# A change to a kernel

A Trainium2 kernel in raw Bass. Each change is traced through the code before it is run; then its result is given, and at the end why.

## The inputs

From the reference program:

~~~python
D_MODEL = 1024
BATCH = 1
SEQ = 1024
DEPTH = 2
N_A = DEPTH // 2
N_B = DEPTH - N_A
RET_HEADS = 4
RET_QK_DIM = D_MODEL // RET_HEADS
RET_V_DIM = 2 * D_MODEL // RET_HEADS
RET_CHUNK = 128
ROPE_BASE = 10000.0
RET_IN_WIDTH = 2 * RET_HEADS * RET_QK_DIM + 2 * RET_HEADS * RET_V_DIM
FOX_HEADS = 16
FOX_HEAD_DIM = D_MODEL // FOX_HEADS
Q_BLOCK = 128
FORGET_BIAS_CENTER = 2.0
D_FF = 4 * D_MODEL
EPS = 1e-6
MAX_POS_OFFSET = 4096
kernel_name = "yoco_retention_forgetting_attention_adaln"
_drawn_inputs = setup_inputs
def setup_inputs(seed: int = 0) -> dict:
    key = jax.random.key(seed)
    ks = jax.random.split(key, 24)
    f32 = jnp.float32
    D = D_MODEL
    def w(k, shape, fan_in, s=1.0):
        return jax.random.normal(k, shape, f32) * (s * fan_in ** -0.5)
    def gain(k, shape):
        return 1.0 + 0.02 * jax.random.normal(k, shape, f32)
    x = jax.random.normal(ks[0], (BATCH, SEQ, D), f32)
    c = jax.random.normal(ks[1], (BATCH, D), f32)
    offset = jax.random.randint(ks[2], (BATCH, 1), 0, MAX_POS_OFFSET, dtype=jnp.int32)
    positions = offset + jnp.arange(SEQ, dtype=jnp.int32)[None, :]
    return {
        "x": x,
        "c": c,
        "positions": positions,
        "norm_mix_gain": gain(ks[3], (DEPTH, D)),
        "norm_mlp_gain": gain(ks[4], (DEPTH, D)),
        "w_ada": w(ks[5], (DEPTH, D, 6 * D), D, 0.5),
        "b_ada": 0.02 * jax.random.normal(ks[6], (DEPTH, 6 * D), f32),
        "w_mlp_in": w(ks[7], (DEPTH, D, D_FF), D),
        "w_mlp_out": w(ks[8], (DEPTH, D_FF, D), D_FF),
        "ret_w_in": w(ks[9], (N_A, D, RET_IN_WIDTH), D),
        "ret_norm_gain": gain(ks[10], (N_A, RET_HEADS, RET_V_DIM)),
        "ret_w_out": w(ks[11], (N_A, RET_HEADS * RET_V_DIM, D), RET_HEADS * RET_V_DIM),
        "kv_norm_gain": gain(ks[12], (D,)),
        "kv_w_ada": w(ks[13], (D, 2 * D), D, 0.5),
        "kv_b_ada": 0.02 * jax.random.normal(ks[14], (2 * D,), f32),
        "kv_w": w(ks[15], (D, 2 * D + FOX_HEADS), D),
        "forget_bias": FORGET_BIAS_CENTER + 0.1 * jax.random.normal(ks[16], (FOX_HEADS,), f32),
        "k_norm_gain": gain(ks[17], (FOX_HEAD_DIM,)),
        "fox_w_in": w(ks[18], (N_B, D, 2 * D), D),
        "q_norm_gain": gain(ks[19], (N_B, FOX_HEAD_DIM)),
        "fox_w_out": w(ks[20], (N_B, D, D), D),
    }
def setup_inputs(seed=0):
    import zlib
    import numpy as np
    out = dict(_drawn_inputs(seed))
    spreads = {}
    factors = {'norm_mix_gain': 7.494,
     'norm_mlp_gain': 4.746,
     'ret_norm_gain': 8.0,
     'kv_norm_gain': 31.413,
     'kv_b_ada': 8.0,
     'forget_bias': 8.0,
     'k_norm_gain': 32.922,
     'q_norm_gain': 32.906}
    for name, (base, spread) in spreads.items():
        noise = np.random.default_rng([zlib.crc32(name.encode()), seed]).standard_normal(out[name].shape)
        drawn = base * np.exp(spread * noise) if base else spread * noise
        out[name] = __import__('jax').numpy.asarray(drawn.astype(out[name].dtype))
    for name, factor in factors.items():
        out[name] = (out[name] * factor).astype(out[name].dtype)
    return out
~~~

## The kernel

This version passes the check below. Parts that the changes do not touch are left out, as marked.

~~~python
from contextlib import ExitStack
import numpy as np
import concourse.bass as bass
from concourse import mybir
ALU = mybir.AluOpType
ACT = mybir.ActivationFunctionType
AX = mybir.AxisListType
F32 = mybir.dt.float32
F32R = mybir.dt.float32r
BF16 = mybir.dt.bfloat16
I32 = mybir.dt.int32
P = 128
D = 1024
S = 1024
KT = D // P
HALF = 512
D_FF = 4 * D
RET_HEADS = 4
RET_DK = D // RET_HEADS
RET_DV = 2 * D // RET_HEADS
VT = RET_DV // P
FOX_HEADS = 16
# ... lines 23 to 30 left out
W_FOX = 80
W_MLP1 = 84
A_QK, A_V, A_G, A_MLP0 = 8, 24, 40, 56
A_FK, A_FV, A_FF, A_FQ, A_OG, A_MLP1, A_OUT = 88, 96, 104, 105, 113, 121, 153
D_RET, D_MLP0, D_FOX, D_MLP1, D_END = 0, 32, 96, 112, 176
Z_RET, Z_MLP0, Z_FOX, Z_MLP1 = 0, 32, 64, 80
ZR_MLP1 = 64
E_QK, E_V, E_G, E_FK, E_FV, E_FQ, E_OG = 16, 80, 80, 144, 176, 176, 208
T_V, T_FK, T_FV, T_FQ = 16, 144, 144, 208
ADA0, ADA1, ADAKV = 0, 48, 96
class Tally:
    def __init__(self, sem):
        self.sem, self.n, self.run = sem, 0, 0
    def add(self, ins):
        ins.then_inc(self.sem, 1)
        self.n += 1
        return self.now()
    def now(self):
        return self.run + self.n
    def loop(self, i, per):
        self.start, self.per = self.n, per
        self.run = i * per
    def end(self, trips):
        assert self.n - self.start == self.per, (self.n - self.start, self.per)
        self.n = self.start + self.per * trips
        self.run = 0
def build(nc, x, vec_a, vec_b, forget_bias, positions, w_ada, kv_w_ada, w_mlp_in, w_mlp_out, ret_w_in,
          ret_w_out, kv_w, fox_w_in, fox_w_out, ret_decay, out):
    with ExitStack() as ctx:
        def sem(name):
            return ctx.enter_context(nc.semaphore(name))
# ... lines 62 to 72 left out
        (h_hi, h_lo), (rq, rk, rv, rg, rdec, rs), (fq, fk, fv, fog, pt1, probs_short), (out_stage,) = region(
            64 * 1024,
            [("h_hi", [P, KT, S], F32R), ("h_lo", [P, KT, S], F32R)],
            [("rq", [P, 2, S], F32), ("rk", [P, 2, S], F32), ("rv", [P, 8, RET_DV], F32),
             ("rg", [P, VT, S], F32), ("rdec", [P, S], F32), ("rs", [P, 2, HALF], F32)],
            [("fq", [P, 2, 2, S], F32), ("fk", [P, 2, 2, S], F32), ("fv", [P, 2, 8, P], F32),
             ("fog", [P, S], F32), ("pt1", [P, 8, HALF], F32), ("probs_short", [P, 2, HALF], F32)],
            [("out_stage", [P, 8, S], F32)])
        (z_hi, z_lo), (stage, cosT, sinT), (_, wf_hi, wf_lo) = region(
            32 * 1024,
            [("z_hi", [P, 4, S], F32R), ("z_lo", [P, 4, S], F32R)],
            [("stage", [P, 6, S], F32), ("cosT", [P, S], F32), ("sinT", [P, S], F32)],
            [("under_stage", [P, 6, S], F32), ("wf_hi", [P, KT, P], F32R), ("wf_lo", [P, KT, P], F32R)])
        w_raw = sb("w_raw", [P, 2, 2048])
        w_hi = sb("w_hi", [P, 2, 2048], F32R)
        w_lo = sb("w_lo", [P, 2, 2048], F32R)
        misc = sb("misc", [P, 5, S])
# ... lines 90 to 93 left out
        one_col = sb("one_col", [P, 1])
# ... lines 95 to 113 left out
        y_ret = misc[:, 0:2, :].rearrange("p a (b n) -> p (a b) n", n=HALF)
        y_sq = misc[:, 2, :].rearrange("p (b n) -> p b n", n=HALF)
# ... lines 116 to 121 left out
        MIX0_G, MLP_G, KV_G, RET_G, C_AT, KG, QG, FREQ = 0, 16, 32, 40, 56, 64, 65, 66
        ps = ctx.enter_context(nc.psum_tensor("ps", [P, 4, 2, HALF], F32))
        pair = [ps[:, b, :, :].rearrange("p a n -> p (a n)") for b in range(4)]
        bank = [ps[:, b // 2, b % 2, :] for b in range(8)]
        ada_ps = bank[6]
# ... lines 127 to 129 left out
        qk_s = scratch("qk_s", (16, P, S))
        g_s = scratch("g_s", (16, P, S))
        v_s = scratch("v_s", (S, 2 * D))
        fk_s = scratch("fk_s", (8, P, S))
        fq_s = scratch("fq_s", (8, P, S))
        og_s = scratch("og_s", (8, P, S))
        fv_s = scratch("fv_s", (S, D))
        fc_s = scratch("fc_s", (2, FOX_HEADS, 2, S))
        const_step, const_ready = sem("const_step"), sem("const_ready")
        small_loaded, pos_loaded, wf_loaded = sem("small_loaded"), sem("pos_loaded"), sem("wf_loaded")
        stage_dma = [sem(f"stage_dma{i}") for i in range(8)]
        w_loaded = [sem(f"w_loaded{i}") for i in range(2)]
        ada_loaded = [sem(f"ada_loaded{i}") for i in range(2)]
        hi_done, lo_done = sem("hi_done"), sem("lo_done")
        w_begun = sem("w_begun")
        a_full, a_free = sem("a_full"), sem("a_free")
        d_full, d_free = sem("d_full"), sem("d_free")
        sq_ready, sq_used, stat_full = sem("sq_ready"), sem("sq_used"), sem("stat_full")
# ... lines 148 to 154 stand in the diff
        rot_done = sem("rot_done")
        t_full, t_copied = sem("t_full"), sem("t_copied")
        hsq_ready, hsum_full = sem("hsq_ready"), sem("hsum_full")
# ... lines 158 to 170 stand in the diff
        logit_full, max_done, exp_done, inv_done, norm_done = (
            [sem(f"{length}_{what}") for length in ("short", "long")]
            for what in ("logit_full", "max_done", "exp_done", "inv_done", "norm_done"))
        pt_full, pt_copied = sem("pt_full"), sem("pt_copied")
        pv_full, pv_read = sem("pv_full"), sem("pv_read")
        out_done = sem("out_done")
        blocks = [(hf, b, max(P * b, HALF * hf), HALF * (hf + 1) - max(P * b, HALF * hf))
# ... lines 178 to 182 left out
        def logit_ps(n):
            return bank[6] if n % 2 == 0 else pair[n // 2 % 2]
        def pt_ps(n):
            return bank[5] if n % 2 == 0 else pair[2]
# ... lines 187 to 190 left out
        def in_part(t, slot, u, k):
            return t[:, slot, k * 256 + u * P:k * 256 + (u + 1) * P]
        def out_part(t, slot, m, k):
            return t[:, slot, k * 512 + m * P:k * 512 + (m + 1) * P]
# ... lines 195 to 202 left out
        def _(sp):
# ... lines 204 to 206 left out
            def load_pair(p, slot, src, first=False):
                if not first:
                    sp.wait_ge(lo_done, p - 1)
                dst = w_raw[:, slot, :].rearrange("p (k m) -> p k m", k=src.shape[1])
                sp.dma_start(dst, src).then_inc(w_loaded[slot], 16)
            def in_pair(w, col):
                return in_w(w)[:, :, bass.ds(col, 256)]
            def out_pair(w, row, j):
                rows = w[bass.ds(row, 512), :].rearrange("(k p) n -> p k n", p=P)
# ... lines 216 to 251 left out
            sp.dma_start(wf_raw[:], in_w(kv_w)[:, :, 2 * D:2 * D + FOX_HEADS]).then_inc(wf_loaded, 16)
# ... lines 253 to 265 left out
        def _(pool):
# ... lines 267 to 275 left out
            for t in range(8):
                pool.dma_start(xin[t], x[t * P:(t + 1) * P, :]).then_inc(stage_dma[t], 16)
# ... lines 278 to 282 left out
            def spill(slot, dst, waited, value):
                wait_run(waited, value)
                pool.dma_start(dst, stage[:, slot, :]).then_inc(stage_dma[slot], 16)
            def v_tiles(dst, unit):
                return dst.rearrange("(b p) n -> p b n", p=P)[:, :, bass.ds(unit * P, P)]
            def spill_v(slot, dst, value):
                wait_run(t_copied, value)
                pool.dma_start(dst, stage[:, slot, :].rearrange("p (b n) -> p b n", n=P))\
                    .then_inc(stage_dma[slot], 16)
            def sum_squares(a):
                for k in range(1, 6):
# ... lines 294 to 297 left out
                    nc.gpsimd.tensor_tensor(rstd[:], before, squared(a)[:, k % 2, :], ALU.add).then_inc(sq_used, 1)
            sum_squares(0)
            with pool.Fori(0, 4) as i:
                for j in range(4):
                    spill(j, qk_s[bass.ds(i * 4 + j, 1)].rearrange("a p n -> p (a n)"),
                          rot_done, i * 2 + (j // 2 + 1))
            with pool.Fori(0, 4) as i:
                for j in range(4):
                    spill_v(T_SLOT + j % 2, v_tiles(v_s, i * 4 + j), i * 4 + (j + 1))
            for j in range(4):
                pool.wait_ge(stage_dma[j], E_G)
            for j in range(2):
                pool.wait_ge(stage_dma[T_SLOT + j], T_FK)
            with pool.Fori(0, 4) as i:
                for j in range(4):
                    spill(j, g_s[bass.ds(i * 4 + j, 1)].rearrange("a p n -> p (a n)"),
# ... lines 314 to 327 stand in the diff
            load_head(0)
            for j in range(4):
                pool.wait_ge(stage_dma[j], E_FK)
            load_gate(0)
            with pool.Fori(1, RET_HEADS) as h:
                wait_run(att_done, h)
# ... lines 334 to 338 left out
            with pool.Fori(0, 2) as i:
                for j in range(4):
                    spill(j, fk_s[bass.ds(i * 4 + j, 1)].rearrange("a p n -> p (a n)"),
# ... lines 342 to 345 left out
            pool.wait_ge(f_cum, 2)
            for side, rows in enumerate(((0, 2), (2, 1))):
                for n, row in enumerate(rows):
                    pool.dma_start(fc_s[side, :, n, :], misc[0:FOX_HEADS, row, :]).then_inc(f_saved, 16)
            with pool.Fori(0, 2) as i:
                for j in range(4):
                    spill(j, fq_s[bass.ds(i * 4 + j, 1)].rearrange("a p n -> p (a n)"),
                          hn_done, i * 4 + (8 + j + 3))
            for j in range(4):
                pool.wait_ge(stage_dma[j], E_OG)
            with pool.Fori(0, 2) as i:
                for j in range(4):
                    spill(j, og_s[bass.ds(i * 4 + j, 1)].rearrange("a p n -> p (a n)"),
                          a_free, i * 4 + (A_OG + j + 1))
            for j in range(2):
                pool.wait_ge(stage_dma[T_SLOT + j], T_FQ)
# ... lines 362 to 377 stand in the diff
            load_fox(0, 0)
            load_fox(1, 1)
            for j in range(4):
                pool.wait_ge(stage_dma[j], E_OG + 32)
            load_og(0)
            with pool.Fori(0, 3) as i:
                for par in range(2):
                    wait_run(pv_read, i * 8 + (par * 4 + 6))
                    load_og(i + i + (par + 1))
                    wait_run(pv_full, i * 8 + (par * 4 + 4))
                    load_fox(i * 2 + (par + 2), par)
            pool.wait_ge(pv_read, 30)
            load_og(7)
# ... lines 391 to 397 stand in the diff
                    act.wait_ge(w_begun, p)
                nc.scalar.activation(w_hi[:, slot, :], w_raw[:, slot, :], ACT.Copy).then_inc(hi_done, 1)
            def squares(a, ready):
                for k in range(KT):
# ... lines 402 to 404 left out
                    nc.scalar.activation(squared(a)[:, k % 2, :], xT[:, k, :], ACT.Square)\
                      .then_inc(sq_ready, 1)
            def root(a):
                act.wait_ge(stat_full, a + 1)
# ... lines 409 to 415 stand in the diff
                    if k >= 2:
                        act.wait_ge(h_lo_done, 8 * b + k - 1)
                    nc.scalar.activation(stage[:, 2 + k % 2, :], stage[:, k % 2, :], ACT.Identity,
# ... lines 419 to 424 stand in the diff
                act.wait_ge(stage_dma[j], slot_free)
                nc.scalar.activation(stage[:, j, :], a_pair(job, j), func).then_inc(a_free, 1)
            def a_pair(job, j):
                base = job if isinstance(job, int) else job_parity
# ... lines 429 to 431 left out
            for f in range(KT):
                act.wait_ge(a_full, f + 1)
                nc.scalar.activation(xT[:, f, :], pair[f % 2], ACT.Copy).then_inc(a_free, 1)
            squares(0, lambda k: (a_free, k + 1))
            prep(0, 0, first=True)
            act.wait_ge(angle_ready, 2)
            nc.scalar.activation(sinT[:], sinT[:], ACT.Sin).then_inc(trig_done, 1)
            nc.scalar.activation(cosT[:], cosT[:], ACT.Sin, scale=-1.0, bias=float(np.pi / 2)).then_inc(trig_done, 1)
            root(0)
            h_high(0, ADA0)
            def in_phase(trips, w_base, a_base, slot_base, per_body, func=ACT.Copy, first=False):
                nonlocal job_parity
                job_parity = a_base
                with act.Fori(0, trips) as i:
                    for j in range(4):
                        if j % 2 == 0:
                            prep(i * 2 + (w_base + j // 2 + 1), (j // 2 + 1) % 2,
                                 first=False)
# ... lines 450 to 452 left out
            in_phase(4, W_V, A_V, E_V, 0)
            in_phase(4, W_G, A_G, E_G, 16, ACT.Silu)
            with act.Fori(0, RET_HEADS) as h:
                def y_out(hf):
# ... lines 457 to 469 stand in the diff
                    act.wait_ge(yvar_ready, h * 2 + (hf + 1))
                    nc.scalar.activation(rstd_ret, rstd_ret, ACT.Exp, scale=-0.5).then_inc(yrstd_done, 1)
                    for v in range(VT):
                        act.wait_ge(z_ready, h * 8 + (4 * hf + v + 1))
                        nc.scalar.activation(z_hi[:, v, hf * HALF:(hf + 1) * HALF], z_ret[:, v % 2, :], ACT.Copy)\
# ... lines 475 to 479 left out
            def mlp(trips, w_base, a_base, ready_base, last=False):
                def slice_(s, fin=False):
                    for j in range(4):
                        if j % 2 == 0:
                            prep(s * 4 + (w_base + j // 2 + 1), (j // 2 + 1) % 2)
                        act.wait_ge(a_full, s * 4 + (a_base + j + 1))
# ... lines 486 to 489 left out
                        nc.scalar.activation(z_hi[:, j, :], relu_out[:, j % 2, :], ACT.Square)\
                          .then_inc(z_hi_done, 1)
                    prep(s * 4 + (w_base + 3), 1)
# ... lines 493 to 502 left out
            def head_norm_phase(trips, w_base, a_base, slot_base, u_base):
                def evac_head(i, j):
                    act.wait_ge(a_full, i * 4 + (a_base + j + 1))
                    act.wait_ge(stage_dma[j], i * 16 + slot_base)
                    nc.scalar.activation(stage[:, j, :], pair[(a_base + j) % 2], ACT.Copy).then_inc(a_free, 1)
# ... lines 508 to 512 left out
                def head_root(i, j):
# ... lines 514 to 517 left out
                    nc.scalar.activation(t, t, ACT.Exp, scale=-0.5).then_inc(hrstd_done, 1)
                with act.Fori(0, trips) as i:
                    prep(i * 2 + (w_base + 1), 1)
# ... lines 521 to 523 left out
                    prep(i * 2 + (w_base + 2), 0)
# ... lines 525 to 532 left out
            squares(2, lambda k: (d_free, D_FOX - 8 + k + 2))
            root(2)
            h_high(2, ADAKV)
            head_norm_phase(2, W_FK, A_FK, E_FK, 0)
            in_phase(2, W_FV, A_FV, E_FV, 0)
            act.wait_ge(wf_zero, 2)
            act.wait_ge(wf_loaded, 16)
            nc.scalar.activation(wf_hi[:, :, 0:FOX_HEADS], wf_raw[:], ACT.Copy).then_inc(wf_hi_done, 1)
# ... lines 541 to 554 stand in the diff
            in_phase(2, W_OG, A_OG, E_OG, 16, ACT.Sigmoid)
            def pt_copy(pr16, n):
                blk = fox_steps[n][1]
                dst = (pt0, pt1)[blk // 4][:, 0:blk + 1, (blk % 4) * P:(blk % 4 + 1) * P]
                act.wait_ge(pt_full, pr16 + (n + 1))
                nc.scalar.activation(dst, pt_ps(n).rearrange("p (b n) -> p b n", n=P)[:, 0:blk + 1, :], ACT.Copy)\
                  .then_inc(pt_copied, 1)
            with act.Fori(0, 2) as g:
                with act.Fori(0, 2) as pp:
                    for par in range(2):
                        pr16 = g * 64 + pp * 32 + par * 16
                        def exps(n):
                            w = P * (fox_steps[n][1] + 1)
                            act.wait_ge(max_done[n % 2], g * 32 + pp * 16 + (par * 8 + n // 2 + 1))
                            nc.scalar.activation(probs(n)[:, 0:w], logit_ps(n)[:, 0:w], ACT.Exp,
# ... lines 570 to 580 left out
                        for hf in range(2):
                            act.wait_ge(pv_read, g * 16 + pp * 8 + (4 * par + hf + 5))
                            nc.scalar.activation(
                                z_hi[:, bass.ds(pp * 2 + par, 1), hf * HALF:(hf + 1) * HALF]
                                .rearrange("p a n -> p (a n)"),
                                y_fox[:, hf * HALF:(hf + 1) * HALF], ACT.Copy).then_inc(z_hi_done, 1)
# ... lines 587 to 592 left out
            for t in range(8):
                act.wait_ge(a_full, A_OUT + t + 1)
                nc.scalar.activation(out_stage[:, t, :], pair[(A_OUT + t) % 2], ACT.Copy).then_inc(a_free, 1)
        @block.vector
        def _(dve):
            step = Tally(dve_step)
            TT, TS, STT = nc.vector.tensor_tensor, nc.vector.tensor_scalar, nc.vector.scalar_tensor_tensor
            def chain(ins):
                step.add(ins)
                dve.wait_ge(dve_step, step.now())
            def prep(p, slot):
                dve.wait_ge(hi_done, p + 1)
                TT(w_lo[:, slot, :], w_raw[:, slot, :], w_hi[:, slot, :].bitcast(F32), ALU.subtract)\
                    .then_inc(lo_done, 1)
# ... lines 607 to 615 left out
            def ada_columns(chunk):
                dve.wait_ge(ada_ps_done, chunk + 1)
                cols = bass.ds(chunk * 8, 8)
                TT(ada[:, cols], ada_ps[:, 0:8], bias_a[:, cols], ALU.add).then_inc(ada_read, 1)
            def modulation(b, scale_at, gain_at):
                STT(out=mod[:, b, :], in0=ada[:, scale_at:scale_at + KT], scalar=1.0,
                    in1=vec[:, gain_at:gain_at + KT], op0=ALU.add, op1=ALU.mult).then_inc(mod_done, 1)
# ... lines 623 to 633 left out
            nc.vector.memset(one_col[:], 1.0).then_inc(d_free, 1)
# ... lines 635 to 641 left out
            nc.vector.tensor_copy(bias_a[:], bank[7][:, 0:112]).then_inc(vec_sb, 1)
            nc.vector.tensor_copy(vec[:], bank[7][:, 128:195]).then_inc(vec_sb, 1)
# ... lines 644 to 656 left out
            dve.wait_ge(a_full, 8)
# ... lines 658 to 679 left out
            def rotary(unit, j):
# ... lines 681 to 688 left out
                TT(x2, x2, t1, ALU.add).then_inc(rot_done, 1)
# ... lines 690 to 699 left out
            def v_copy(n, j, slot_free):
                dve.wait_ge(t_full, n + (j + 1))
                dve.wait_ge(stage_dma[T_SLOT + j % 2], slot_free)
# ... lines 703 to 719 left out
            def add_job(job, m, gate, src=None):
                dve.wait_ge(d_full, job + (m + 1))
                STT(out=xT[:, m, :], in0=pair[2 + m % 2] if src is None else src, scalar=ada[:, gate + m:gate + m + 1],
                    in1=xT[:, m, :], op0=ALU.mult, op1=ALU.add).then_inc(d_free, 1)
            dve.wait_ge(ada_read, 14)
            with dve.Fori(0, RET_HEADS) as h:
# ... lines 726 to 732 left out
                def z(hf, v):
                    cols = slice(hf * HALF, (hf + 1) * HALF)
                    if v == 0:
                        dve.wait_ge(ret_g_loaded, h * 16 + 16)
                    dve.wait_ge(y_copied, h * 8 + (4 * hf + v + 1))
                    if hf or v >= 2:
                        dve.wait_ge(z_lo_done, h * 8 + (4 * hf + v - 1))
                    STT(out=z_ret[:, v % 2, :], in0=y_ret[:, v, :], scalar=gain_now[:, v:v + 1],
                        in1=rg[:, v, cols], op0=ALU.mult, op1=ALU.mult).then_inc(y_used, 1)
# ... lines 742 to 744 left out
                def z_low(hf, v):
                    cols = slice(hf * HALF, (hf + 1) * HALF)
                    n = h * 8 + (4 * hf + v + 1)
                    dve.wait_ge(z_hi_done, n)
                    TT(z_lo[:, v, cols], z_ret[:, v % 2, :], z_hi[:, v, cols].bitcast(F32), ALU.subtract)\
                        .then_inc(z_lo_done, 1)
                def add_squares(hf, v):
                    dve.wait_ge(y_squared, h * 8 + (4 * hf + v + 1))
# ... lines 753 to 755 left out
                    TT(y_acc, before, y_sq[:, v % 2, :], ALU.add).then_inc(ysq_added, 1)
# ... lines 757 to 780 left out
            def mlp(trips, w_base, a_base, d_base, z_base, ready_base, gate, last=False):
                def slice_(s, fin=False):
                    def low(j):
                        dve.wait_ge(z_hi_done, s * 4 + (z_base + j + 1))
                        dve.wait_ge(z_ready, s * 4 + (ready_base + j + 1))
                        TT(z_lo[:, j, :], sq_out[:, j % 2, :], z_hi[:, j, :].bitcast(F32), ALU.subtract)\
                            .then_inc(z_lo_done, 1)
                    for j in range(4):
# ... lines 789 to 791 left out
                        dve.wait_ge(z_lo_done, s * 4 + (z_base + j - 1))
# ... lines 793 to 805 left out
            def norm(a, b, scale_at, gain_at):
                modulation(b, scale_at, gain_at)
                if a is not None:
                    dve.wait_ge(rstd_done, a + 1)
                normed(b)
            norm(1, 1, ADA0 + 32, MLP_G)
            mlp(8, W_MLP0, A_MLP0, D_MLP0, Z_MLP0, Z_MLP0, ADA0 + 40)
            def head_norms(trips, w_base, a_base, u_base, gain_at):
# ... lines 814 to 817 left out
                with dve.Fori(0, trips) as i:
                    prep(i * 2 + (w_base + 1), 1)
                    prep(i * 2 + (w_base + 2), 0)
                    for j in range(4):
                        apply(i * 4 + u_base, j)
            norm(2, 2, ADAKV + 8, KV_G)
# ... lines 824 to 831 left out
                v_copy(i * 4 + 16, 3, i * 32 + (T_FV + 16))
            H16 = FOX_HEADS
            for t in (wf_hi, wf_lo):
                nc.vector.memset(t[:].bitcast(F32), 0.0).then_inc(wf_zero, 1)
# ... lines 836 to 842 stand in the diff
            dve.wait_ge(f_ln, 1)
            chain(STT(out=f_soft, in0=f_val, scalar=0.0, in1=f_soft, op0=ALU.min, op1=ALU.subtract))
# ... lines 845 to 853 stand in the diff
            head_norms(2, W_FQ, A_FQ, 8, QG)
            with dve.Fori(0, 2) as i:
                for j in (0, 2):
                    prep(i * 2 + (W_OG + j // 2 + 1), (j // 2 + 1) % 2)
            with dve.Fori(0, 2) as g:
                with dve.Fori(0, 2) as pp:
                    for par in range(2):
                        pr4 = g * 16 + pp * 8 + par * 4
                        pr = g * 4 + pp * 2 + par
                        def row_max(n):
                            dve.wait_ge(logit_full[n % 2], pr * 8 + (n // 2 + 1))
# ... lines 865 to 867 left out
                        def scale_probs(n):
                            dve.wait_ge(exp_done[n % 2], pr * 8 + (n // 2 + 1))
# ... lines 870 to 872 left out
                            dve.wait_ge(inv_done[n % 2], pr * 8 + (n // 2 + 1))
                            TS(probs(n)[:, 0:w], probs(n)[:, 0:w], inv, None, ALU.mult).then_inc(norm_done[n % 2], 1)
                        def y_gate(n):
                            hd, grp, src = fox_values[n]
                            mine, cols = slice(64 * hd, 64 * hd + 64), slice(grp * HALF, (grp + 1) * HALF)
# ... lines 878 to 880 left out
                        def z_half(hf):
                            dve.wait_ge(pv_read, pr4 + (5 + hf))
                            dve.wait_ge(z_hi_done, pr * 2 + (Z_FOX + hf + 1))
                            kt, cols = bass.ds(pp * 2 + par, 1), slice(hf * HALF, (hf + 1) * HALF)
                            TT(z_lo[:, kt, cols].rearrange("p a n -> p (a n)"), y_fox[:, cols],
                               z_hi[:, kt, cols].rearrange("p a n -> p (a n)").bitcast(F32), ALU.subtract)\
                                .then_inc(z_lo_done, 1)
# ... lines 888 to 891 left out
                        for short in range(2, 16, 2):
# ... lines 893 to 896 left out
                            if short == 8:
                                dve.wait_ge(og_loaded, pr * 16 + 16)
# ... lines 899 to 913 left out
        def _(pe):
            MM = nc.tensor.matmul
            def split_product(outs, hi, lo, b_hi, b_lo, k, last_k, begin, end):
                first, last = k == 0, k == last_k
                for hf in range(2):
                    cols = slice(hf * HALF, (hf + 1) * HALF)
                    m = MM(outs[hf], hi, b_hi[:, k, cols], start=first, stop=False)
                    if begin is not None and hf == 0:
                        m.then_inc(begin, 1)
                    MM(outs[hf], hi, b_lo[:, k, cols], start=False, stop=False)
                for hf in range(2):
                    cols = slice(hf * HALF, (hf + 1) * HALF)
                    m = MM(outs[hf], lo, b_hi[:, k, cols], start=False, stop=last)
                if last:
                    m.then_inc(end, 1)
            def in_unit(p, slot, u, a_job, a_par, h_ready=None):
                if u == 0:
                    pe.wait_ge(lo_done, p + 1)
                pe.wait_ge(a_free, a_job - 1)
                outs = (bank[2 * a_par], bank[2 * a_par + 1])
                for k in range(KT):
                    if h_ready is not None:
# ... lines 936 to 951 stand in the diff
                        pe.wait_ge(sq_used, 5 * a + 5)
                    else:
                        pe.wait_ge(sq_ready, 8 * a + 6 + n)
                    for hf in range(2):
                        cols = slice(hf * HALF, (hf + 1) * HALF)
                        m = MM(stat_ps[:, cols], mean_all[:], src[:, cols], start=n == 0, stop=n == 2)
                m.then_inc(stat_full, 1)
            def ada_sums(chunk, first=False):
                pe.wait_ge(ada_acc_done, chunk * 8 + 8)
                if not first:
                    pe.wait_ge(ada_read, chunk)
                for c in range(8):
                    m = MM(ada_ps[:, c:c + 1], ada_acc[:, c * P:(c + 1) * P], one_col[:, 0:1], start=c == 0, stop=c == 7,
# ... lines 965 to 968 left out
            nc.tensor.transpose(bank[7][:, 0:112], rows_a[:], ident[0:112, 0:112]).then_inc(vec_ps, 1)
            nc.tensor.transpose(bank[7][:, 128:195], rows_b[:], ident[0:67, 0:67]).then_inc(vec_ps, 1)
            for f in range(KT):
                if f >= 2:
                    pe.wait_ge(a_free, f - 1)
                for t in range(8):
                    if f == 0:
                        pe.wait_ge(stage_dma[t], 16)
                    m = nc.tensor.transpose(pair[f % 2][:, t * P:(t + 1) * P], xin[t][:, f * P:(f + 1) * P], ident[:])
                m.then_inc(a_full, 1)
# ... lines 979 to 988 left out
            def in_two_units(p, slot, a_job, a_par, h_ready):
                pe.wait_ge(lo_done, p + 1)
                for k in range(KT):
                    pe.wait_ge(h_lo_done, h_ready + k + 1)
                    for u in range(2):
                        par = (a_par + u) % 2
# ... lines 995 to 999 left out
            def in_body(i, w_base, a_base, h_ready, after=None, joint=False):
# ... lines 1001 to 1011 left out
                for j in range(4):
                    in_unit(i * 2 + (w_base + j // 2), j // 2, j % 2, i * 4 + (a_base + j), (a_base + j) % 2,
# ... lines 1014 to 1022 left out
                in_body(i, W_V, A_V, 0, lambda j: v_transposes(i * 4 + A_V, i * 4, j))
                ada_sums(i + 6)
            with pe.Fori(0, 4) as i:
                in_body(i, W_G, A_G, 0)
                ada_sums(i + 10)
# ... lines 1028 to 1037 stand in the diff
                        m = MM(bank[4 + n % 2][:, 0:w], rk[:, d, b * P:(b + 1) * P], rq[:, d, q0:q0 + w],
                               start=d == 0, stop=d == 1)
                    m.then_inc(score_full, 1)
                def value(n):
                    hf, b, q0, w = blocks[n]
                    pe.wait_ge(score_done, h * NB + (n + 1))
                    if n == 4:
                        pe.wait_ge(y_copied, h * 8 + 4)
                    last = n in (3, NB - 1)
                    for v in range(VT):
                        m = MM(bank[v][:, HALF - w:HALF], rv[:, b, v * P:(v + 1) * P], rs[:, n % 2, 0:w],
# ... lines 1049 to 1051 left out
                def y_sums(hf):
                    pe.wait_ge(ysq_added, h * 6 + (3 * hf + 3))
                    MM(bank[7], mean_all[:], y_acc, start=True, stop=True).then_inc(yvar_full, 1)
# ... lines 1055 to 1061 left out
                pe.wait_ge(lo_done, h * 2 + (W_RET + 1))
                def half_job(m, hf):
                    out_bank = ret_pair(m)[:, hf * HALF:(hf + 1) * HALF]
                    if m >= 2 and hf == 0:
                        pe.wait_ge(y_copied, h * 8 + 8)
                    cols = slice(hf * HALF, (hf + 1) * HALF)
                    for k in range(4):
                        pe.wait_ge(z_lo_done, h * 8 + (4 * hf + k + 1))
                        hi, lo = out_part(w_hi, 0, m, k), out_part(w_lo, 0, m, k)
                        mm = MM(out_bank, hi, z_hi[:, k, cols], start=k == 0, stop=False)
                        if m == 0 and hf == 0 and k == 0:
                            mm.then_inc(w_begun, 1)
                        MM(out_bank, hi, z_lo[:, k, cols], start=False, stop=False)
                        mm = MM(out_bank, lo, z_hi[:, k, cols], start=False, stop=k == 3)
                    if hf == 1:
                        mm.then_inc(d_full, 1)
                    elif m == 0:
                        mm.then_inc(att_done, 1)
# ... lines 1080 to 1085 left out
                    half_job(m, 1)
                for m in range(4, 8):
                    out_job(h * 2 + (W_RET + m // 4), m // 4, m, h * 8 + D_RET)
            def mlp(trips, w_base, a_base, d_base, z_base, h_ready):
                with pe.Fori(0, trips) as s:
# ... lines 1091 to 1098 stand in the diff
                pe.wait_ge(hsq_ready, u + (j + 1))
                if j >= 2:
                    pe.wait_ge(hvar_ready, u + (j - 1))
                for hf in range(2):
                    cols = slice(hf * HALF, (hf + 1) * HALF)
                    m = MM(pair[2 + j % 2][:, cols], mean_head[:], stage[:, T_SLOT + j % 2, cols], start=True, stop=True)
# ... lines 1105 to 1112 left out
            for k in range(KT):
                split_product((bank[2 * (A_FF % 2)], bank[2 * (A_FF % 2) + 1]), wf_hi[:, k, :], wf_lo[:, k, :],
                              h_hi, h_lo, k, KT - 1, None, a_full)
            with pe.Fori(0, 2) as i:
                in_body(i, W_FQ, A_FQ, 24, lambda j: head_sums(i * 4 + 8, j), joint=True)
# ... lines 1118 to 1120 left out
            pe.wait_ge(hvar_ready, 16)
            with pe.Fori(0, 2) as g:
                with pe.Fori(0, 2) as pp:
                    for par in range(2):
                        pr16 = g * 64 + pp * 32 + par * 16
# ... lines 1126 to 1132 stand in the diff
                            last = n - 2 if n % 2 == 0 else n - 4
                            if last >= 0:
                                pe.wait_ge(exp_done[n % 2], pr8 + (last // 2 + 1))
                            dst = logit_ps(n)
                            q = fq[0:66, par, hd, i * P:(i + 1) * P]
                            if w > HALF:
                                MM(dst[:, 0:HALF], q, fk[0:66, par, hd, 0:HALF], start=True, stop=True)
                            c0 = HALF * (i // 4)
                            MM(dst[:, c0:w], q, fk[0:66, par, hd, c0:w], start=True, stop=False)
# ... lines 1142 to 1153 left out
                        def values(n):
                            hd, grp, dst = fox_values[n]
                            if n % 2 == 0:
                                pe.wait_ge(fox_v_loaded[par], g * 32 + pp * 16 + 16)
# ... lines 1158 to 1161 left out
                            for b in range(nb):
                                c = max(0, P * (b - 4 * grp))
                                m = MM(bank[dst][:, c:HALF], fv[:, par, b, :], pt[:, b, c:HALF],
# ... lines 1165 to 1175 left out
                            if rnd < 6:
                                logits(long + 4)
                            if rnd == 3:
                                values(0)
                                values(1)
# ... lines 1181 to 1188 stand in the diff
                pe.wait_ge(a_free, A_OUT + t - 1)
                for f in range(KT):
                    if t == 0:
                        pe.wait_ge(d_free, D_END - 8 + f + 2)
                    m = nc.tensor.transpose(pair[(A_OUT + t) % 2][:, f * P:(f + 1) * P], xT[:, f, t * P:(t + 1) * P],
                                            ident[:])
                m.then_inc(a_full, 1)
def kernel(x, c, positions, norm_mix_gain, norm_mlp_gain, w_ada, b_ada, w_mlp_in, w_mlp_out, ret_w_in,
# ... lines 1197 to 1205 left out
    def rows(a):
        return np.reshape(np.asarray(a), (-1, P))
    vec_a = np.concatenate([rows(b_ada), rows(kv_b_ada)])
    k_gain, q_gain = np.asarray(k_norm_gain).reshape(1, -1), np.asarray(q_norm_gain).reshape(1, -1)
    vec_b = np.concatenate([rows(norm_mix_gain), rows(norm_mlp_gain), rows(kv_norm_gain), rows(ret_norm_gain),
                            rows(c), np.concatenate([k_gain, k_gain], 1), np.concatenate([q_gain, q_gain], 1),
# ... lines 1212 to 1228 left out
~~~

## The check

Each version is built for the chip and then run in the instruction-level simulator with its race detector on. The run must end, and the outputs must be finite and agree with the reference within bounds. A version can fail by a data race, a semaphore race, a deadlock, NaN or inf, wrong values, a read of memory that it has not written, or a refusal by the build. The simulator fills memory that was never written with NaN and refuses most reads of bytes that still belong to an earlier tile. The race detector takes semaphore waits and drains, with what follows from them, as order. Queue order serves between TensorE's matmuls and transposes, except in the row-tile case below; on another engine it does not order a compute instruction's write after an earlier compute instruction's read, whatever the distance. It also counts as data races, when nothing orders them, two engines on one PSUM bank and 32-partition quadrant, reads included; two matmuls from different row tiles of one tiling mode into one bank and quadrant; and two Pool instructions in which different Q7 cores both read or both write the same 16 partitions, the cores being counted from each operand's start partition. A wait on an engine's compute instruction covers its earlier compute instructions. Most reads of SBUF or PSUM bytes last written under another tensor's name are refused, padding included.

## Change 1, to the kernel above

~~~diff
--- before.py
+++ after.py
@@ -148,7 +148,7 @@
         var_ready, rstd_done = sem("var_ready"), sem("rstd_done")
         xn_ready, h_done, h_hi_done, h_lo_done = (
             sem("xn_ready"), sem("h_done"), sem("h_hi_done"), sem("h_lo_done"))
-        dve_step, act_step = sem("dve_step"), sem("act_step")
+        dve_step = sem("dve_step")
         vec_ps, vec_sb, c_done, mod_done = sem("vec_ps"), sem("vec_sb"), sem("c_done"), sem("mod_done")
         ada_acc_done, ada_ps_done, ada_read = sem("ada_acc_done"), sem("ada_ps_done"), sem("ada_read")
         angle_ready, trig_done = sem("angle_ready"), sem("trig_done")
@@ -158,13 +158,14 @@
         hvar_ready, hrstd_done = sem("hvar_ready"), sem("hrstd_done")
         hn_done = sem("hn_done")
         z_ready, z_hi_done, z_lo_done = sem("z_ready"), sem("z_hi_done"), sem("z_lo_done")
-        ret_loaded, ret_g_loaded, att_done = sem("ret_loaded"), sem("ret_g_loaded"), sem("att_done")
+        ret_loaded = [sem(f"ret_loaded{i}") for i in range(2)]
+        ret_g_loaded, att_done = sem("ret_g_loaded"), sem("att_done")
         score_full, score_done = sem("score_full"), sem("score_done")
         y_full, y_copied, y_squared, y_used = sem("y_full"), sem("y_copied"), sem("y_squared"), sem("y_used")
         ysq_added, yvar_full, yvar_ready, yrstd_done = (
             sem("ysq_added"), sem("yvar_full"), sem("yvar_ready"), sem("yrstd_done"))
         wf_hi_done, wf_lo_done, wf_zero = sem("wf_hi_done"), sem("wf_lo_done"), sem("wf_zero")
-        f_z, f_abs, f_ln, f_cum, f_saved = sem("f_z"), sem("f_abs"), sem("f_ln"), sem("f_cum"), sem("f_saved")
+        f_exp, f_abs, f_ln, f_cum, f_saved = sem("f_exp"), sem("f_abs"), sem("f_ln"), sem("f_cum"), sem("f_saved")
         fox_qk_loaded = [sem(f"fox_qk_loaded{i}") for i in range(2)]
         fox_v_loaded = [sem(f"fox_v_loaded{i}") for i in range(2)]
         og_loaded = sem("og_loaded")
@@ -314,14 +315,16 @@
                           a_free, i * 4 + (A_G + j + 1))
             pool.wait_ge(a_full, A_MLP0)
             def load_head(h):
-                def tiles(src, first, n):
-                    return src[bass.ds(first, n)].rearrange("a p n -> p a n")
-                pool.dma_start(rq[:], tiles(qk_s, h * 2, 2)).then_inc(ret_loaded, 16)
-                pool.dma_start(rk[:], tiles(qk_s, h * 2 + 8, 2)).then_inc(ret_loaded, 16)
-                pool.dma_start(rdec[:], ret_decay[bass.ds(h, 1)].rearrange("a p n -> p (a n)"))\
-                    .then_inc(ret_loaded, 16)
-                pool.dma_start(rv[:], v_s.rearrange("(b p) n -> p b n", p=P)[:, :, bass.ds(h * RET_DV, RET_DV)])\
-                    .then_inc(ret_loaded, 16)
+                def tokens(src, first, hf):
+                    return src[bass.ds(first, 2), :, hf * HALF:(hf + 1) * HALF].rearrange("a p n -> p a n")
+                for hf in range(2):
+                    cols = slice(hf * HALF, (hf + 1) * HALF)
+                    pool.dma_start(rq[:, :, cols], tokens(qk_s, h * 2, hf)).then_inc(ret_loaded[hf], 16)
+                    pool.dma_start(rk[:, :, cols], tokens(qk_s, h * 2 + 8, hf)).then_inc(ret_loaded[hf], 16)
+                    pool.dma_start(rdec[:, cols], ret_decay[bass.ds(h, 1), :, cols].rearrange("a p n -> p (a n)"))\
+                        .then_inc(ret_loaded[hf], 16)
+                    rows = v_s[cols, bass.ds(h * RET_DV, RET_DV)].rearrange("(b p) n -> p b n", p=P)
+                    pool.dma_start(rv[:, 4 * hf:4 * hf + 4, :], rows).then_inc(ret_loaded[hf], 16)
             def load_gate(h):
                 pool.dma_start(rg[:], g_s[bass.ds(h * VT, VT)].rearrange("a p n -> p a n"))\
                     .then_inc(ret_g_loaded, 16)
@@ -362,16 +365,15 @@
             pool.wait_ge(f_saved, 64)
             pool.wait_ge(a_full, A_MLP1)
             def load_fox(pr, par):
-                for hd in range(2):
-                    def head_rows(src):
-                        return src[bass.ds(pr, 1), 64 * hd:64 * hd + 64, :].rearrange("a p n -> p (a n)")
-                    def gate_rows(side):
-                        return fc_s[side, bass.ds(pr * 2 + hd, 1), :, :].rearrange("a r n -> (a r) n")
-                    done = fox_qk_loaded[par]
-                    pool.dma_start(fq[0:64, par, hd, :], head_rows(fq_s)).then_inc(done, 16)
-                    pool.dma_start(fk[0:64, par, hd, :], head_rows(fk_s)).then_inc(done, 16)
-                    pool.dma_start(fq[64:66, par, hd, :], gate_rows(0)).then_inc(done, 16)
-                    pool.dma_start(fk[64:66, par, hd, :], gate_rows(1)).then_inc(done, 16)
+                def head_rows(src):
+                    return src[bass.ds(pr, 1)].rearrange("a (h p) n -> p (a h) n", p=64)
+                def gate_rows(side):
+                    return fc_s[side, bass.ds(pr * 2, 2), :, :].rearrange("h r n -> r h n")
+                done = fox_qk_loaded[par]
+                pool.dma_start(fq[0:64, par, :, :], head_rows(fq_s)).then_inc(done, 16)
+                pool.dma_start(fk[0:64, par, :, :], head_rows(fk_s)).then_inc(done, 16)
+                pool.dma_start(fq[64:66, par, :, :], gate_rows(0)).then_inc(done, 16)
+                pool.dma_start(fk[64:66, par, :, :], gate_rows(1)).then_inc(done, 16)
                 pool.dma_start(fv[:, par, :, :], v_tiles(fv_s, pr)).then_inc(fox_v_loaded[par], 16)
             def load_og(pr):
                 pool.dma_start(fog[:], og_s[bass.ds(pr, 1)].rearrange("a p n -> p (a n)")).then_inc(og_loaded, 16)
@@ -391,7 +393,6 @@
             sum_squares(3)
         @block.scalar
         def _(act):
-            step = Tally(act_step)
             def prep(p, slot, first=False):
                 act.wait_ge(w_loaded[slot], (p // 2) * 16 + 16 if isinstance(p, int) else p * 8 + (16 - 8 * slot))
                 if not first:
@@ -409,7 +410,7 @@
                 nc.scalar.activation(rstd[:], stat_ps, ACT.Ln, bias=EPS).then_inc(var_ready, 1)
                 act.wait_ge(var_ready, a + 1)
                 nc.scalar.activation(rstd[:], rstd[:], ACT.Exp, scale=-0.5).then_inc(rstd_done, 1)
-            def h_high(b, shift):
+            def h_high(b, shift, old_h_used=None):
                 act.wait_ge(mod_done, b + 1)
                 for k in range(KT):
                     act.wait_ge(xn_ready, 8 * b + k + 1)
@@ -419,6 +420,8 @@
                                          scale=mod[:, b, k:k + 1], bias=ada[:, shift + k:shift + k + 1])\
                       .then_inc(h_done, 1)
                     act.wait_ge(h_done, 8 * b + k + 1)
+                    if k == 0 and old_h_used:
+                        act.wait_ge(a_full, old_h_used)
                     nc.scalar.activation(h_hi[:, k, :], stage[:, 2 + k % 2, :], ACT.Copy).then_inc(h_hi_done, 1)
             def evac(job, j, slot_free, func=ACT.Copy):
                 act.wait_ge(a_full, job + (j + 1))
@@ -457,13 +460,18 @@
                     act.wait_ge(y_full, h * 2 + (hf + 1))
                     if hf == 1:
                         act.wait_ge(y_used, h * 8 + 4)
-                    for v in range(VT):
+                    def copy(v):
                         nc.scalar.activation(y_ret[:, v, :], bank[v], ACT.Copy).then_inc(y_copied, 1)
-                    for v in range(VT):
+                    def square(v):
                         if v >= 2:
                             act.wait_ge(ysq_added, h * 6 + (3 * hf + 1))
-                        act.wait_ge(y_copied, h * 8 + (4 * hf + v + 1))
-                        nc.scalar.activation(y_sq[:, v % 2, :], y_ret[:, v, :], ACT.Square).then_inc(y_squared, 1)
+                        if hf == 0:
+                            act.wait_ge(y_copied, h * 8 + (v + 1))
+                        nc.scalar.activation(y_sq[:, v % 2, :], y_ret[:, v, :] if hf == 0 else bank[v], ACT.Square)\
+                          .then_inc(y_squared, 1)
+                    for what in ((copy, square), (square, copy))[hf]:
+                        for v in range(VT):
+                            what(v)
                     act.wait_ge(yvar_full, h * 2 + (hf + 1))
                     nc.scalar.activation(rstd_ret, bank[7], ACT.Ln, scale=float(D // RET_DV), bias=EPS)\
                       .then_inc(yvar_ready, 1)
@@ -541,14 +549,13 @@
             act.wait_ge(a_full, A_FF + 1)
             nc.scalar.activation(misc[0:FOX_HEADS, 0, :], pair[A_FF % 2][0:FOX_HEADS, :], ACT.Identity,
                                  bias=f_bias[:, 0:1]).then_inc(a_free, 1)
+            h_high(3, ADA1, old_h_used=A_FQ)
             act.wait_ge(f_abs, 1)
-            nc.scalar.activation(misc[0:FOX_HEADS, 1, :], misc[0:FOX_HEADS, 1, :], ACT.Exp, scale=-1.0)
-            step.add(nc.scalar.activation(misc[0:1, 4, 0:1], one_col[0:1, 0:1], ACT.Copy))
-            act.wait_ge(act_step, step.now())
+            nc.scalar.activation(misc[0:FOX_HEADS, 1, :], misc[0:FOX_HEADS, 1, :], ACT.Exp, scale=-1.0)\
+              .then_inc(f_exp, 1)
+            act.wait_ge(f_exp, 1)
             nc.scalar.activation(misc[0:FOX_HEADS, 1, :], misc[0:FOX_HEADS, 1, :], ACT.Ln, bias=1.0)\
               .then_inc(f_ln, 1)
-            act.wait_ge(a_full, A_FQ)
-            h_high(3, ADA1)
             for j in range(2):
                 act.wait_ge(stage_dma[T_SLOT + j], T_FQ)
             head_norm_phase(2, W_FQ, A_FQ, E_FQ, 8)
@@ -836,7 +843,10 @@
             dve.wait_ge(wf_hi_done, 1)
             dve.wait_ge(wf_loaded, 16)
             TT(wf_lo[:, :, 0:H16], wf_raw[:], wf_hi[:, :, 0:H16].bitcast(F32), ALU.subtract).then_inc(wf_lo_done, 1)
-            f_val, f_soft, f_one, f_sum = (misc[0:H16, n, :] for n in (0, 1, 2, 3))
+            for j in range(4):
+                dve.wait_ge(stage_dma[j], E_FV)
+            norm(None, 3, ADA1 + 8, MIX0_G + 8)
+            f_val, f_soft, f_one = (misc[0:H16, n, :] for n in (0, 1, 2))
             dve.wait_ge(a_free, A_FF + 1)
             STT(out=f_soft, in0=f_val, scalar=-1.0, in1=f_val, op0=ALU.mult, op1=ALU.max).then_inc(f_abs, 1)
             nc.vector.memset(f_one, 1.0)
@@ -845,9 +855,6 @@
             nc.vector.tensor_tensor_scan(f_val, f_one, f_soft, 0.0, ALU.mult, ALU.add).then_inc(f_cum, 1)
             dve.wait_ge(f_cum, 1)
             TS(f_soft, f_val, -1.0, None, ALU.mult).then_inc(f_cum, 1)
-            for j in range(4):
-                dve.wait_ge(stage_dma[j], E_FV)
-            norm(None, 3, ADA1 + 8, MIX0_G + 8)
             chain(TS(vec[:, QG:QG + 1], vec[:, QG:QG + 1], float(FOX_DH) ** -0.5, None, ALU.mult))
             for j in range(2):
                 dve.wait_ge(stage_dma[T_SLOT + j], T_FQ)
@@ -936,16 +943,24 @@
                         pe.wait_ge(h_lo_done, h_ready + k + 1)
                     split_product(outs, in_part(w_hi, slot, u, k), in_part(w_lo, slot, u, k), h_hi, h_lo, k,
                                   KT - 1, w_begun if (u == 0 and k == 0) else None, a_full)
-            def out_job(p, slot, m, d_job, z_count=None, z_parts=1):
+            def out_job(p, slot, m, d_job):
                 if m % 4 == 0:
                     pe.wait_ge(lo_done, p + 1)
                 pe.wait_ge(d_free, d_job + m)
                 outs = (bank[4 + 2 * (m % 2)], bank[5 + 2 * (m % 2)])
                 for k in range(4):
-                    if m == 0 and z_count is not None:
-                        pe.wait_ge(z_lo_done, z_count + (k + 1) * z_parts)
                     split_product(outs, out_part(w_hi, slot, m % 4, k), out_part(w_lo, slot, m % 4, k), z_hi, z_lo,
                                   k, 3, w_begun if (m % 4 == 0 and k == 0) else None, d_full)
+            def out_two_jobs(p, slot, d_job, z_count, z_parts=1):
+                pe.wait_ge(lo_done, p + 1)
+                for k in range(4):
+                    pe.wait_ge(z_lo_done, z_count + (k + 1) * z_parts)
+                    for m in range(2):
+                        if k == 0:
+                            pe.wait_ge(d_free, d_job + m)
+                        split_product((bank[4 + 2 * m], bank[5 + 2 * m]), out_part(w_hi, slot, m, k),
+                                      out_part(w_lo, slot, m, k), z_hi, z_lo, k, 3,
+                                      w_begun if m == 0 and k == 0 else None, d_full)
             def norm_sums(a):
                 for n, src in enumerate((rstd[:], squared(a)[:, 0, :], squared(a)[:, 1, :])):
                     if n == 0:
@@ -1028,10 +1043,12 @@
             pe.wait_ge(a_free, A_MLP0)
             pe.wait_ge(ada_read, 14)
             with pe.Fori(0, RET_HEADS) as h:
-                pe.wait_ge(ret_loaded, h * 64 + 64)
+                pe.wait_ge(ret_loaded[0], h * 64 + 64)
                 pe.wait_ge(d_free, h * 8 + 1)
                 def score(n):
                     hf, b, q0, w = blocks[n]
+                    if n == 4:
+                        pe.wait_ge(ret_loaded[1], h * 64 + 64)
                     if n >= 2:
                         pe.wait_ge(score_done, h * NB + (n - 1))
                     for d in range(2):
@@ -1091,8 +1108,9 @@
                     in_two_units(s * 4 + w_base, 0, s * 4 + a_base, a_base % 2, h_ready)
                     for j in (2, 3):
                         in_unit(s * 4 + (w_base + 1), 1, j % 2, s * 4 + (a_base + j), (a_base + j) % 2)
-                    for m in range(8):
-                        out_job(s * 4 + (w_base + 2 + m // 4), m // 4, m, s * 8 + d_base, s * 4 + z_base)
+                    out_two_jobs(s * 4 + (w_base + 2), 0, s * 8 + d_base, s * 4 + z_base)
+                    for m in range(2, 8):
+                        out_job(s * 4 + (w_base + 2 + m // 4), m // 4, m, s * 8 + d_base)
             norm_sums(1)
             mlp(8, W_MLP0, A_MLP0, D_MLP0, Z_MLP0, 8)
             def head_sums(u, j):
@@ -1126,7 +1144,7 @@
                         pr8 = g * 32 + pp * 16 + par * 8
                         pr4 = g * 16 + pp * 8 + par * 4
                         pe.wait_ge(d_free, g * 8 + (D_FOX + 1))
-                        pe.wait_ge(fox_qk_loaded[par], g * 256 + pp * 128 + 128)
+                        pe.wait_ge(fox_qk_loaded[par], g * 128 + pp * 64 + 64)
                         def logits(n):
                             hd, i = fox_steps[n]
                             w = P * (i + 1)
@@ -1181,8 +1199,9 @@
                         values(2)
                         values(3)
                 pe.wait_ge(pv_read, g * 16 + 18)
-                for m in range(8):
-                    out_job(g * 2 + (W_FOX + m // 4), m // 4, m, g * 8 + D_FOX, g * 8 + Z_FOX, 2)
+                out_two_jobs(g * 2 + W_FOX, 0, g * 8 + D_FOX, g * 8 + Z_FOX, 2)
+                for m in range(2, 8):
+                    out_job(g * 2 + (W_FOX + m // 4), m // 4, m, g * 8 + D_FOX)
             norm_sums(3)
             mlp(8, W_MLP1, A_MLP1, D_MLP1, Z_MLP1, 32)
             for t in range(8):
~~~

### Trace

1. The hunks in order.
   - `act_step` is dropped. `ret_loaded` becomes two semaphores, and `f_z` becomes `f_exp`.
   - `load_head` becomes eight DMAs, four per token half of `rq`, `rk`, `rdec`, `rv`.
   - `load_fox` becomes four q/k DMAs, each covering both heads, plus the unchanged `fv` one.
   - The ScalarE `step` tally is dropped, and `h_high` gains `old_h_used`.
   - `y_out` is reordered for `hf == 1`: squares come from `bank[v]` first, copies second.
   - The forget-gate block now runs after `h_high(3)` on ScalarE and after `norm(None, 3, ...)` on VectorE.
   - `out_two_jobs` interleaves output jobs 0 and 1 over banks 4 to 7, in `mlp` and in the fox part.
   - The wait on `ret_loaded` is split in two, and the one on `fox_qk_loaded` is renumbered.

2. `ret_loaded`. Each half receives rq, rk, rdec and rv, so 4 x 16 = 64 per head. The waits are `h * 64 + 64`: 64 at h=0, 128 at h=1, 256 at h=3. Each half counts 64 per trip, so these agree. The Trainium skill's DMA page warns that intermediate counts say nothing about landed bytes; here every wait is for the full sum of the DMAs in flight on that semaphore. The next head's increments follow `wait_run(att_done, h)`, and `att_done` comes from a product PE issues from z, behind its own `ret_loaded[1]` wait.

3. Do blocks 0 to 3 read only the first half? `blocks` gives `max(P * b, HALF * hf)`, and `n in (3, NB - 1)` marks the last block of each half, so n=0..3 is hf=0 with b=0..3. They read `rk` columns b*128 to (b+1)*128, `rq` columns 128b to 512, and `rv[:, 0..3]`. All of that lies in half 0. n=4 is hf=1, and the wait `ret_loaded[1]` stands before its first matmul. `value(4)` and later follow `score(4)` through `score_done`. VectorE reads `rdec` after `score_full`; its index is in left-out lines. With either absolute query columns or query minus key block, hf=0 stays below column 512 and hf=1 is covered by the second wait.

4. Shapes. `rq[:, :, cols]` is [128, 2, 512], against [2, 128, 512] turned to "p a n". `rv[:, 4hf:4hf+4, :]` is [128, 4, 512], from 512 rows of `v_s` split as (4, 128). The `rdec` slice is [128, 512] on both sides. All match, with dim 0 as the partitions on the SBUF side.

5. `load_fox`. The source `"a (h p) n -> p (a h) n"` with p=64 gives [64, 2, 1024], and `fq[0:64, par, :, :]` has the same shape; h=1 takes source rows 64 to 127, as the old `64 * hd` did. `gate_rows` gives [r=2, h=2, 1024] from `fc_s[side, pr*2 .. pr*2+1]`, which lands in partitions 64 and 65 as before. The count is 4 x 16 = 64 per load, one load per (g, pp) for each par. The waits run 64, 128 (g=0), 192, 256 (g=1), and `g * 128 + pp * 64 + 64` gives exactly those. `fc_s` is complete by `f_saved >= 64`.

6. `y_out`, hf=1. Suspicion: can PE overwrite `bank[v]` while the new squares read it? PE's reuse for `m >= 2` waits `y_copied >= h*8+8`. That is now the last copy, issued after every square, and a wait on an instruction covers its engine's earlier ones. The squares start after `y_full >= h*2+2`, so the banks are complete. Closed by `pe.wait_ge(y_copied, h * 8 + 8)`.

7. Does the new order make a cycle? Squares v=2,3 wait `ysq_added >= h*6+4`, the first VectorE add of hf=1. That add waits only `y_squared >= h*8+6`, which squares 0 and 1 supply. The copies, and so `y_copied` 5 to 8, now come after that add. A VectorE `z(1, v)` standing before `add_squares(1, 1)` would block. The z results need the hf=1 reciprocal root, which itself needs `y_sums(1)` and all three adds, so z(1) belongs behind the adds; the exact order is in left-out lines 757 to 780. PE's `half_job` with m>=2 waits for the copies, but the adds need nothing from it. No cycle is seen.

8. `y_ret` and `y_sq` reuse. The hf=1 copies overwrite `y_ret` after `y_used >= h*8+4`. ScalarE's own hf=0 squares, which read `y_ret`, are covered because ScalarE waited `yvar_full`, which follows `ysq_added`, which follows `y_squared`. The same chain frees both `y_sq` slots. The missing `y_copied` wait for hf=1 is harmless, since that square reads PSUM.

9. Forget gate on ScalarE. `Exp` increments `f_exp`, `act.wait_ge(f_exp, 1)` follows, and `Ln` then reads the same row. The old copy into `misc[0:1, 4, 0:1]` has no printed reader. VectorE waits `f_ln` before its next use of `f_soft`. The `f_one` memset is covered before the scan by `chain`, whose wait is on a later VectorE instruction.

10. Order across engines. VectorE makes `wf_lo`, then runs norm 3, then waits `a_free >= 105`. ScalarE waits `a_full >= 105`, evacuates FF (that `a_free`), runs `h_high(3)`, then waits `f_abs`. For its operands, PE's FF product needs only `wf_lo` and the old h. Norm 3 and `h_high(3)` feed each other k by k. Both reach `f_abs` afterwards. No deadlock.

11. Does norm 3 overwrite old h too early? ScalarE writes `h_hi` after `a_full >= A_FQ` = 105, equal to `A_FF + 1`, the increment of the last FF matmul. PE completes matmuls in order, as the Trainium skill's TensorE page states. VectorE's `h_lo` write needs the new `h_hi`, so it comes later still.

12. Does it overwrite `stage` too early? VectorE waits `stage_dma[j] >= E_FV` = 144 + 32 = 176 for j=0..3, and has waited `t_full` for all the V transposes. ScalarE writes slots 2 and 3 only after `xn_ready`. `wf_hi` and `wf_lo` lie behind `under_stage`, clear of slots 0 to 3.

13. `out_two_jobs` in `mlp`. m=0 uses banks 4,5 and m=1 banks 6,7, as in `out_job`. For each bank `start` comes at k=0 and `stop` at k=3, so two open groups never share a bank and neither `first_mm` clears the other's bits. `d_full` rises for m=0, then m=1. `w_begun` rises once, at m=0, k=0; `out_job` raises it again only at m=4, so two for the output jobs of a slice, as before. The wait `d_free >= d_job + 1` needs only the previous slice's job 7 add, which depends on earlier `d_full`.

14. In fox, job 1 now starts in banks 6 and 7 after only the first `z_lo_done` pair. Can `bank[6]` still be read as short logits? PE has waited `pv_read >= g*16+18`, every gate of the group. Those depend on all values, and so on all transposed probabilities, which follow the maxima and exponentials. Value banks themselves are read by the gates. Each k waits `g*8 + 64 + 2(k+1)`, both halves of row k.

15. Forecast: no fault is found on the printed lines. The riskiest new access is ScalarE squaring out of `bank[v]` before the copies; `pe.wait_ge(y_copied, h * 8 + 8)` closes it. The remaining doubt lies in the unseen VectorE order around `add_squares`. The version is expected to pass.

Verdict before the run: it passes the check (chance of passing: 86 in 100).

### Result

The version passed the check.

## Why change 1 passed

A near version failed with a data race:

~~~text
PsumBankConflict: PSUM bank conflict (core 0): PE WRITE(ps) and the earlier Activation READ(ps) both use PSUM bank 0, partitions 0-31, and nothing orders them: the earlier instruction is Activation instruction #115 and engine PE is only synchronized with Activation instructions through #114.
Prior Instruction I-1458 : ACT Activation out=[dt.float32@misc_set+2048:[[5120, 128], [1, 512]]] in=[dt.float32@ps_set:[[4096, 128], [1, 512]], 0, 1, 0] func=ActivationFunctionType.Square  update:S[y_squared]++1
[cut]
~~~

From that version to this one:

~~~diff
--- before.py
+++ after.py
@@ -466,5 +466,8 @@
                         if v >= 2:
                             act.wait_ge(ysq_added, h * 6 + (3 * hf + 1))
-                        nc.scalar.activation(y_sq[:, v % 2, :], bank[v], ACT.Square).then_inc(y_squared, 1)
+                        if hf == 0:
+                            act.wait_ge(y_copied, h * 8 + (v + 1))
+                        nc.scalar.activation(y_sq[:, v % 2, :], y_ret[:, v, :] if hf == 0 else bank[v], ACT.Square)\
+                          .then_inc(y_squared, 1)
                     for what in ((copy, square), (square, copy))[hf]:
                         for v in range(VT):
~~~

The easiest place to break is `y_out`, where ScalarE empties `bank[v]` while PE waits on `y_copied`.

For hf=0, PE is released at block 4 by `pe.wait_ge(y_copied, h * 8 + 4)`, which the four copies meet. A square placed after those copies must not touch `bank[v]`, and here it reads `y_ret[:, v, :] if hf == 0`. For hf=1 the squares do read `bank[v]`, but they precede the copies. So `pe.wait_ge(y_copied, h * 8 + 8)`, met by the last copy, covers them too.

The near version had no such choice: its hf=0 squares read `bank[v]` behind the copies. Its message shows a Square reading PSUM bank 0, Activation instruction #115, with PE synchronized only through #114. #114 is likely the fourth copy and the PE write likely `value(4)`; the message names neither.

The deciding rules come from the check: a wait covers an engine's earlier instructions, not later ones, and two engines on one bank and quadrant conflict, reads included. The Trainium skill's PSUM page says the same pairing raises `PSUM_COLLISION` on the chip.

The trace in hindsight. The forecast was right. Step 6 decided it for hf=1, and step 8 noted that hf=0 squares "read y_ret". The gap is that hf=0's release, `pe.wait_ge(y_copied, h * 8 + 4)` at `n == 4`, was never traced, and that is likely the release concerned in the near version's race.

Step 7 rested on left-out lines for VectorE's order around `add_squares`, as did the "only" in "that add waits only". Step 10's "needs only wf_lo and the old h" also rested on unprinted lines. The pass settles both doubts for the simulator: no deadlock arose.

To carry over. When a PSUM read is moved among an engine's instructions, check for each half whether it stands before or after the instruction whose count releases the bank to PE; a read behind it is not covered by that count and, unless another wait or a drain orders it, needs a cure, such as coming from the SBUF copy, being moved ahead of that instruction, or being given a release of its own.
